# A change to a kernel

A Trainium2 kernel in Tile. Each change is traced through the code before it is run; then its result is given, and at the end why.

## The inputs

From the reference program:

~~~python
D_MODEL = 1024
BATCH = 1
SEQ = 512
DEPTH = 2
HEAD_DIM = 64
D_FF = 2816
D_PLE = 256
ATTN_Q_HEADS = 8
ATTN_KV_HEADS = 2
ATTN_GROUP = ATTN_Q_HEADS // ATTN_KV_HEADS
WINDOW = 128
ROPE_THETA = 500000.0
ROPE_DIM = HEAD_DIM // 4
MLSTM_HEADS = 4
MLSTM_CHUNK = 64
MLSTM_CONV = 4
GATE_CAP = 15.0
RWKV_HEADS = 4
RWKV_W_RANK = 64
RWKV_A_RANK = 64
RWKV_G_RANK = 128
RWKV_GN_EPS = 64e-5
NORM_EPS = 1e-6
NEG_INF = -1e30
ATTN_W = ATTN_Q_HEADS * HEAD_DIM
KV_W = ATTN_KV_HEADS * HEAD_DIM
MLSTM_W = MLSTM_HEADS * HEAD_DIM
RWKV_W = RWKV_HEADS * HEAD_DIM
D_MIX = ATTN_W + MLSTM_W + RWKV_W
ATTN_COLS = ATTN_W + 2 * KV_W
MLSTM_COLS = 4 * MLSTM_W + 2 * MLSTM_HEADS
RWKV_COLS = 3 * RWKV_W + RWKV_W_RANK + RWKV_A_RANK + RWKV_G_RANK
D_IN = ATTN_COLS + MLSTM_COLS + RWKV_COLS
DEPTH_2 = 1
N_HEADS_A = 8
N_KV_A = 2
GQA_GROUP = N_HEADS_A // N_KV_A
N_HEADS_B = 8
WIDTH_A = N_HEADS_A * HEAD_DIM
WIDTH_B = N_HEADS_B * HEAD_DIM
KV_WIDTH_A = N_KV_A * HEAD_DIM
CONV_WIDTH = 3
def setup_inputs(seed=0):
    out = dict(first_inputs(seed))
    for name, value in second_inputs(seed + 1).items():
        if name != "x":
            out[name + "_2"] = value
    return out
def setup_inputs(seed=0):
    import zlib
    import numpy as np
    out = dict(_drawn_inputs(seed))
    spreads = {}
    factors = {'attn_sinks': 6.024,
     'mlstm_i_bias': 8.0,
     'rwkv_k_k': 7.556,
     'rwkv_ln_b': 5.182,
     'ln_ffn2_post': 2.792,
     'ln_ple_pre': 3.942,
     'qa_norm_g_2': 8.0,
     'ka_norm_g_2': 8.0,
     'qb_norm_g_2': 6.523,
     'kb_norm_g_2': 8.0,
     'outa_norm_g_2': 4.639,
     'outb_norm_g_2': 4.156,
     'norm2_g_2': 3.239,
     'conv_b_2': 8.0}
    for name, (base, spread) in spreads.items():
        noise = np.random.default_rng([zlib.crc32(name.encode()), seed]).standard_normal(out[name].shape)
        drawn = base * np.exp(spread * noise) if base else spread * noise
        out[name] = __import__('jax').numpy.asarray(drawn.astype(out[name].dtype))
    for name, factor in factors.items():
        out[name] = (out[name] * factor).astype(out[name].dtype)
    return out
~~~

## The kernel

This version passes the check below. Parts that the changes do not touch are left out, as marked.

~~~python
import math
from contextlib import ExitStack, contextmanager
import numpy as np
import concourse.bass as bass
import concourse.tile as tile
from concourse import mybir
F32 = mybir.dt.float32
F32R = mybir.dt.float32r
BF16 = mybir.dt.bfloat16
I32 = mybir.dt.int32
AF = mybir.ActivationFunctionType
ALU = mybir.AluOpType
AX = mybir.AxisListType
PSUM = bass.MemoryType.PSUM
S, D, DFF, DEPTH = 512, 1024, 2816, 2
NT, P = 4, 128
KD, KF = D // P, DFF // P
EPS = 1e-6
KAPPA = math.exp(-0.5)
NEG = -1e30
def _const_table():
    f = np.float32
# ... lines 23 to 26 left out
    same = (row // 64) == (col // 64)
# ... lines 28 to 41 left out
    c["invf"] = np.broadcast_to(np.tile(inv.astype(f), NT), (P, 8 * NT))
# ... lines 43 to 48 left out
    mult = (d <= 64).astype(int) + ((d <= 256) & (d % 4 == 0)) + (d % 16 == 0)
    c = {"dist": d, "lnm": np.where(mult > 0, np.log(np.maximum(mult, 1)), NEG)}
    tok = np.arange(S)
# ... lines 52 to 59 left out
def _offsets(table):
    off, o = {}, 0
    for k, v in table.items():
        off[k] = (o, v.shape[1])
        o += v.shape[1]
    return off, o
C_OFF, C_N = _offsets(CONST)
C2_OFF, C2_N = _offsets(CONST2)
PV_OFF, PV_N = _offsets({k: np.zeros((1, n)) for k, n in (
    ("mu", 8), ("w0", 2), ("a0", 2), ("kk", 2), ("ka", 2), ("rk", 2), ("conv", 16))})
RW_OFF, RW_N = _offsets({k: np.zeros((1, n)) for k, n in (
    ("lnw", 256), ("lnb", 256), ("mnorm", 256), ("sinks", 8), ("ib", 4), ("fb", 4))})
GAINS = ["ln_ffn1_pre", "ln_ffn1_post", "ln_mix_pre", "ln_mix_post", "ln_ffn2_pre", "ln_ffn2_post",
         "ln_ple_pre", "ln_ple_post"]
def lay_out(inp):
# ... lines 75 to 77 left out
    def chans(v):
        return v.reshape(-1, P).T
# ... lines 80 to 87 left out
    def t_chunks(w):
        return c(w.reshape(KD, P, -1, 256).transpose(2, 1, 0, 3))
    def n_chunks(w):
        return c(w.reshape(-1, P, w.shape[1]).transpose(1, 0, 2))
    def halves(w):
        return c(w.reshape(-1, P, 2, 512).transpose(2, 1, 0, 3))
    for l in range(DEPTH):
        for f in (1, 2):
            o[f"f{f}i{l}"] = t_chunks(a[f"w_ffn{f}_in"][l])
            o[f"f{f}o{l}"] = halves(a[f"w_ffn{f}_out"][l])
        w = a["w_in"][l]
        o[f"wr{l}"] = t_chunks(w[:, 1800:2824])
        o[f"wqk{l}"] = t_chunks(w[:, 768:1280])
        o[f"wa{l}"] = n_chunks(np.concatenate([w[:, 0:768], w[:, 1792:1800], w[:, 1280:1792]], axis=1))
        o[f"wo{l}"] = halves(a["w_out"][l])
        o[f"wg{l}"] = halves(a["w_ple_gate"][l])
        o[f"wp{l}"] = halves(a["w_ple_proj"][l])
# ... lines 105 to 110 left out
        o[f"rw{l}"] = c(np.concatenate(
            [a["rwkv_ln_w"][l], a["rwkv_ln_b"][l], a["mlstm_norm"][l], a["attn_sinks"][l],
             a["mlstm_i_bias"][l], a["mlstm_f_bias"][l]])[None])
    o["w2i"] = n_chunks(a["w_in_2"])
    o["w2o"] = halves(a["w_out_2"])
    o["w2u"] = t_chunks(a["w_up_2"])
    o["w2d"] = halves(a["w_down_2"])
# ... lines 118 to 120 left out
def staggered(gens, depth, lag):
    todo, live = list(gens), []
    since = lag
    while todo or live:
        if todo and len(live) < depth and (since >= lag or not live):
            live.append(todo.pop(0))
            since = 0
        for g in list(live):
            if next(g, live) is live:
                live.remove(g)
        since += 1
        yield
def weave(*streams):
    live = list(streams)
    while live:
        for s in list(live):
            for _ in range(s[1]):
                if next(s[0], live) is live:
                    live.remove(s)
                    break
class Kernel:
    def __init__(self, tc, io, out):
        self.tc, self.nc, self.io, self.out = tc, tc.nc, io, out
        self.turn = self.turn2 = 0
    def setup(self, es):
        tc, nc = self.tc, self.nc
        pool = lambda n, b, **k: es.enter_context(tc.tile_pool(name=n, bufs=b, **k))
        self.const = pool("const", 1)
        self.wr = pool("wr", 2)
        self.ws = pool("ws", 3)
        self.act = pool("act", 1)
        self.t4 = pool("t4", 7)
        self.t2 = pool("t2", 2)
        self.sg = pool("sg", 8)
        self.ps = pool("ps", 1, space=PSUM)
        self.ct = self.const.tile([P, C_N], F32, name="consts")
        nc.sync.dma_start(self.ct, self.io["consts"])
        self.x = self.const.tile([P, NT, D], F32, name="x")
        for t in range(NT):
            nc.sync.dma_start(self.x[:, t], self.io["x"][t * P:(t + 1) * P])
        self.mhalf = self.const.tile([P, 16], F32, name="mhalf")
        nc.gpsimd.memset(self.mhalf, -0.5)
    @contextmanager
    def phase(self, name):
        with self.tc.tile_pool(name="sm_" + name, bufs=1) as self.sm:
            with self.tc.tile_pool(name=name, bufs=1) as pool:
                yield pool
    def c(self, name):
        o, n = C_OFF[name]
        return self.ct[:, o:o + n]
    @property
    def ident(self):
        return self.c("ident")
    def bank(self, tag, shape=(P, 512)):
        return self.ps.tile(list(shape), F32, tag=tag, name="ps" + tag, bufs=2)
    def mm_ps(self, shape=(P, 512)):
        self.turn ^= 1
        return self.bank("AB"[self.turn], shape)
    def tr_ps(self, shape=(P, 512)):
        self.turn2 ^= 1
        return self.bank("CD"[self.turn2], shape)
    def gain(self, i):
        g = self.t4.tile([P, D], F32, tag="t4", name="gain")
        self.nc.gpsimd.dma_start(g, self.io["gains"][i].partition_broadcast(P))
        return g
    def small(self, n=1, tag=None):
        bufs = 4 if tag else 8
        tag = tag or f"s{n}"
        return self.sm.tile([P, n], F32, tag=tag, name=tag, bufs=bufs)
    def gsmall(self, n=1, tag="s1"):
        return self.sg.tile([P, n], F32, tag=tag, name=tag)
    def rsqrt(self, out, in_, scale, add):
        nc = self.nc
        n = in_.shape[-1]
        m = self.gsmall(tag="rs") if n == 1 else self.small(n, tag=f"rs{n}")
        nc.vector.tensor_scalar(m, in_, scale, add, ALU.mult, ALU.add)
        nc.gpsimd.tensor_tensor(out, m, self.mhalf[:, :n], ALU.pow)
    def split(self, h, l, src):
        self.nc.scalar.copy(h, src)
        self.nc.vector.tensor_sub(l, src, h.bitcast(F32))
    def split_w(self, src, shape):
        h = self.ws.tile(shape, F32R, tag="wh", name="wh")
        l = self.ws.tile(shape, F32R, tag="wl", name="wl")
        self.split(h, l, src)
        return h, l
    def mm3(self, out, a, b, start, stop):
        mm = self.nc.tensor.matmul
        mm(out, a[0], b[0], start=start, stop=False)
        mm(out, a[0], b[1], start=False, stop=False)
        mm(out, a[1], b[0], start=False, stop=stop)
    def norm_t(self, gain, pool=None):
        nc = self.nc
        pool = pool or self.act
        hi = pool.tile([P, KD, S], F32R, tag="xh", name="xh")
        lo = pool.tile([P, KD, S], F32R, tag="xl", name="xl")
        for t in range(NT):
            junk = self.t2.tile([P, D], BF16, tag="junk", name="junk", bufs=1)
            ssq = self.gsmall()
            nc.scalar.activation(junk, self.x[:, t], AF.Square, accum_out=ssq)
            r = self.gsmall()
            self.rsqrt(r, ssq, 1.0 / D, EPS)
            xn = self.t4.tile([P, D], F32, tag="t4", name="xn")
            nc.vector.scalar_tensor_tensor(xn, self.x[:, t], r, gain, ALU.mult, ALU.mult)
            for q in range(2):
                p = self.tr_ps((P, 4, P))
                for k in range(4):
                    nc.tensor.transpose(p[:, k], xn[:, (4 * q + k) * P:(4 * q + k + 1) * P], self.ident)
                self.split(hi[:, 4 * q:4 * q + 4, t * P:(t + 1) * P], lo[:, 4 * q:4 * q + 4, t * P:(t + 1) * P], p)
        return hi, lo
    def proj_t(self, xs, tiles, first=0):
        nc = self.nc
        hi, lo = xs
        raws = {}
        def piece(ch, half):
            if id(ch) not in raws:
                raws[id(ch)] = raw = self.wr.tile([P, KD, 256], F32, tag="raw", name="raw")
                nc.sync.dma_start(raw, ch)
            return self.split_w(raws[id(ch)][:, :, half * P:(half + 1) * P], [P, KD, P])
        todo = []
        for n, (ch, half, take) in enumerate(tiles):
            w, p = piece(ch, half), self.mm_ps()
            if n < first:
                todo.append((w, p, take))
                if n < first - 1:
                    continue
            else:
                todo = [(w, p, take)]
            cuts = [(0, 256), (256, 512)] if n < first else [(0, 512)]
            for a, b in cuts:
                for w, p, take in todo:
                    for k in range(KD):
                        self.mm3(p[:, a:b], (w[0][:, k], w[1][:, k]), (hi[:, k, a:b], lo[:, k, a:b]),
                                 k == 0, k == KD - 1)
                    if b == 512:
                        take(p)
            todo = []
    def proj_n(self, lhs, w, kn, take, n=512, group=4):
        nc = self.nc
        ps = [self.mm_ps((P, n)) for _ in range(NT)]
        k0 = 0
        while k0 < kn:
            nk = (kn - 1) % group + 1 if k0 == 0 else group
            raw = self.wr.tile([P, nk, n], F32, tag="raw", name="raw")
            nc.sync.dma_start(raw, w[:, k0:k0 + nk])
            ws = []
            for q in range(0, nk, 2):
                h, l = self.split_w(raw[:, q:q + 2], [P, min(2, nk - q), n])
                ws += [(h[:, i], l[:, i]) for i in range(min(2, nk - q))]
            for t in range(NT):
                for q in range(nk):
                    k = k0 + q
                    self.mm3(ps[t], lhs(k, t), ws[q], k == 0, k == kn - 1)
                if k0 + nk == kn:
                    take(t, ps[t])
            k0 += nk
    def post(self, gain, mul):
        nc = self.nc
        ya = [self.t4.tile([P, 2, 512], F32, tag="t4", name="ya") for _ in range(2)]
        sq = [self.gsmall(2, tag="ysq") for _ in range(NT)]
        def take(half):
            def f(t, p, src=None):
                cs = slice(512 * half, 512 * half + 512)
                junk = self.t2.tile([P, 512], BF16, tag="junk", name="junk", bufs=1)
                nc.scalar.activation(junk, p, AF.Square, accum_out=sq[t][:, half:half + 1])
                y0 = ya[t // 2][:, t % 2]
                y = y0 if half == 0 else self.t2.tile([P, 512], F32, tag="yb", name="yb")
                nc.vector.tensor_mul(y, p, gain[:, cs])
                if half == 1:
                    tot, r = self.gsmall(), self.gsmall()
                    nc.vector.tensor_add(tot, sq[t][:, 0:1], sq[t][:, 1:2])
                    self.rsqrt(r, tot, 1.0 / (D * mul * mul), EPS / (mul * mul))
                    for h, yy in ((0, y0), (1, y)):
                        xx = self.x[:, t, 512 * h:512 * h + 512]
                        nc.vector.scalar_tensor_tensor(xx, yy, r, xx, ALU.mult, ALU.add)
            return f
        return take
    def add_x(self, half):
        def f(t, p):
            xx = self.x[:, t, 512 * half:512 * half + 512]
            self.nc.vector.tensor_add(xx, p, xx)
        return f
    def ffn_out(self, pool, g, w, take):
        def lhs_of():
            have = {}
            def lhs(k, t):
                if k not in have:
                    h = pool.tile([P, S], F32R, tag="gh", name="gh", bufs=5)
                    l = pool.tile([P, S], F32R, tag="gl", name="gl", bufs=5)
                    self.split(h, l, g[:, k])
                    have[k] = (h, l)
                h, l = have[k]
                return h[:, t * P:(t + 1) * P], l[:, t * P:(t + 1) * P]
            return lhs
        for half in range(2):
            self.proj_n(lhs_of(), w[half], KF, take(half))
    def ffn(self, l, f):
        nc, io = self.nc, self.io
        base = 8 * l + (0 if f == 1 else 4)
        with self.phase(f"ffn{l}{f}") as pool:
            xs = self.norm_t(self.gain(base))
            gpost = self.gain(base + 1)
            g = pool.tile([P, KF, S], F32, name="g")
            w = io[f"f{f}i{l}"]
            chunks = [w[i] for i in range(22)]
            sl = {}
            def gate(m):
                def take(p):
                    nc.scalar.activation(g[:, m], p, AF.Silu)
                return take
            def up(m):
                def take(p):
                    nc.vector.tensor_mul(g[:, m], p, g[:, m])
                return take
            tiles = []
            for m in range(KF):
                tiles += [(chunks[m // 2], m % 2, gate(m)), (chunks[11 + m // 2], m % 2, up(m))]
            self.proj_t(xs, tiles, first=3)
            self.ffn_out(pool, g, io[f"f{f}o{l}"], self.post(gpost, 0.5))
    def ple(self, l):
        nc, io = self.nc, self.io
        with self.phase(f"ple{l}") as pool:
            pt = pool.tile([P, 2, S], F32, name="pt")
            nc.sync.dma_start(pt, io["pt"][l])
            ph = pool.tile([P, 2, S], F32R, name="ph")
            pl = pool.tile([P, 2, S], F32R, name="pl")
            self.split(ph, pl, pt)
            pr = pool.tile([P, NT, D], F32, name="pr")
            tok = lambda t: slice(t * P, (t + 1) * P)
            def keep(half):
                def f(t, p):
                    nc.scalar.copy(pr[:, t, 512 * half:512 * half + 512], p)
                return f
            for half in range(2):
                self.proj_n(lambda k, t: (ph[:, k, tok(t)], pl[:, k, tok(t)]), io[f"wp{l}"][half], 2, keep(half))
            hi, lo = self.norm_t(self.gain(8 * l + 6), pool)
            gpost = self.gain(8 * l + 7)
            post = self.post(gpost, 1.0)
            def gate(half):
                def f(t, p):
                    sg = pool.tile([P, 512], F32, tag="sg", name="sg", bufs=2)
                    nc.scalar.activation(sg, p, AF.Sigmoid)
                    yy = pr[:, t, 512 * half:512 * half + 512]
                    nc.vector.tensor_mul(yy, sg, yy)
                    post(half)(t, yy)
                return f
            for half in range(2):
                self.proj_n(lambda k, t: (hi[:, k, tok(t)], lo[:, k, tok(t)]), io[f"wg{l}"][half], KD, gate(half))
    def rope_tables(self):
        self.cos = self.const.tile([P, NT, 8], F32, name="cos")
        self.sin = self.const.tile([P, NT, 8], F32, name="sin")
        with self.phase("rope"):
            self.rope_tables_()
    def rope_tables_(self):
        nc = self.nc
        n = NT * 8
        pi = self.sm.tile([P, NT], I32, tag="posi", name="posi", bufs=1)
        nc.sync.dma_start(pi, self.io["pos"])
        pf = self.sm.tile([P, NT], F32, tag="posf", name="posf", bufs=1)
        nc.vector.tensor_copy(pf, pi)
        ang = self.sm.tile([P, NT, 8], F32, tag="ang", name="ang", bufs=1)
        nc.vector.tensor_tensor(ang, pf.unsqueeze(2).to_broadcast([P, NT, 8]),
                                self.c("invf").rearrange("p (t j) -> p t j", t=NT), ALU.mult)
        cnt = self.sm.tile([P, NT, 8], F32, tag="cnt", name="cnt", bufs=1)
        magic = 1.5 * 2.0 ** 23
        def parts(value, bits, lsb, steps):
            out, rest = [], value
            for _ in range(steps):
                q = math.floor(rest / 2.0 ** lsb)
                out.append(q * 2.0 ** lsb)
                rest -= q * 2.0 ** lsb
                lsb -= bits
            return out
# ... lines 393 to 407 left out
    def mix(self, l):
        nc, io, tc = self.nc, self.io, self.tc
        V, A, T, G = nc.vector, nc.scalar, nc.tensor, nc.gpsimd
        tok = lambda t: slice(t * P, (t + 1) * P)
        with self.phase(f"mix{l}") as pool:
            tl = lambda name, shape, dt=F32: pool.tile(list(shape), dt, tag=name, name=name)
# ... lines 414 to 419 left out
            def vec(name, i=0):
                o, _ = PV_OFF[name]
                return pv[:, o + i:o + i + 1]
            def row(name):
                o, n = RW_OFF[name]
                return rows[:, o:o + n]
# ... lines 426 to 428 left out
            V.tensor_scalar(hb, pv[:, PV_OFF["w0"][0]:PV_OFF["w0"][0] + 4], 0.5, None, ALU.mult)
            oka = tl("oka", [P, 2])
            V.tensor_scalar(oka, pv[:, PV_OFF["ka"][0]:PV_OFF["ka"][0] + 2], -1.0, 1.0, ALU.mult, ALU.add)
            xs = self.norm_t(self.gain(8 * l + 2))
            u = {}
            X = {}
            for pair in (("xwa", "xg"), ("cs", "a"), ("kk", "t1")):
                x2 = self.t4.tile([P, 2, S], F32, tag="t4", name="x2")
                X[pair[0]], X[pair[1]] = x2[:, 0], x2[:, 1]
            def shift(mt, tag):
                def take(p):
                    t = X[tag] if tag in X else tl(tag, [P, S])
                    A.activation(t, p, AF.Copy, scale=omu[:, mt:mt + 1])
                    V.scalar_tensor_tensor(t[:, 1:], p[:, 0:S - 1], vec("mu", mt), t[:, 1:], ALU.mult, ALU.add)
                    u[mt] = t
                return take
# ... lines 445 to 447 left out
            VN = self.t4.tile([P, NT, 256], F32, tag="t4", name="VN")
            def shift_v(i):
                def take(p):
                    shift(4 + i, "t1")(p)
                    q = self.bank("D", (P, NT, P))
                    for t in range(NT):
                        T.transpose(q[:, t], u[4 + i][:, tok(t)], self.ident)
                    A.copy(VN[:, :, i * P:(i + 1) * P], q)
                return take
# ... lines 457 to 471 left out
            PL = tl("PL", [P, 2, 8])
            bon = tl("bon", [P, 2, 8])
            ab = []
            for i in range(2):
# ... lines 476 to 503 left out
                rst = self.t2.tile([2, S], F32, tag="t2", name="rst")
# ... lines 505 to 526 left out
            def take_kv(t, p):
                A.copy(qk[t][:, 512:640], p[:, 0:128])
                A.copy(va[:, t], p[:, 128:256])
                V.tensor_copy(iff[:, t], p[:, 256:264])
            def take_vo(t, p):
                v1 = vo[t][:, 0:260].rearrange("p (h d) -> p h d", h=4)
                G.memset(v1[:, :, 64:65], 1.0)
                A.copy(v1[:, :, 0:64], p[:, 0:256].rearrange("p (h d) -> p h d", h=4))
                o = vo[t][:, 260:516]
                A.activation(o, p[:, 256:512], AF.Tanh, scale=0.5)
                V.tensor_scalar(o, o, 0.5, 0.5, ALU.mult, ALU.add)
# ... lines 538 to 541 left out
            def take_conv(j, tag):
                def take(p):
                    c = X[tag]
                    wv = lambda tap: vec("conv", 4 * tap + j)
                    A.activation(c, p, AF.Copy, scale=wv(3))
                    for tap in (2, 1, 0):
                        s = 3 - tap
                        V.scalar_tensor_tensor(c[:, s:], p[:, 0:S - s], wv(tap), c[:, s:], ALU.mult, ALU.add)
                    th = self.t2.tile([P, S], F32, tag="t2", name="th")
                    A.activation(th, c, AF.Tanh, scale=0.5)
                    V.scalar_tensor_tensor(c, th, 1.0, c, ALU.add, ALU.mult)
                    conv[j] = c
# ... lines 554 to 559 left out
            def group(t):
                tag = "AB"[t % 2]
                reg = self.act.tile([P, 8, 4, P], F32, tag=("xh", "xl")[t % 2], name="reg")
# ... lines 563 to 567 left out
                par = lambda ap, e: ap.rearrange("p (i e) n -> p e i n", e=2)[:, e]
                def grams(e, *pairs):
                    p = self.bank(tag, (P, len(pairs), 2, P))
                    for n, (a, b) in enumerate(pairs):
                        for i in range(2):
                            T.matmul(p[:, n, i], hd[2 * i + e][a], hd[2 * i + e][b])
                    return p
# ... lines 575 to 591 left out
                BK = pool.tile([P, 2, 256], F32, tag="BK", name="BK", bufs=2)
# ... lines 593 to 628 left out
                AU = Mt
                A.copy(AU, p)
                yield
                QT = Zz[:, 0:2]
# ... lines 633 to 639 left out
                GT, HH = Nn[:, 0:2], Nn[:, 2:4]
# ... lines 641 to 655 left out
                for c in range(2):
# ... lines 657 to 660 left out
                    new = pool.tile([P, 2, 64], F32, tag="state", name="state", bufs=4)
# ... lines 662 to 675 left out
                y = pool.tile([P, 4, 64], F32, tag="yn", name="yn", bufs=2)
# ... lines 677 to 699 left out
                jk = self.sm.tile([P, 4, 64], F32, tag="jk", name="jk", bufs=2)
# ... lines 701 to 714 left out
                z = pool.tile([P, 2, 2, P], F32R, tag=f"g{t}", name="yr")
                self.split(z[:, 0], z[:, 1], q)
                yr[t] = z
            ya, ym = [], []
            weave((staggered([group(t) for t in range(NT)], 2, 17), 2),
                  (self.sliding(pool, qk, va, row("sinks"), ya), 1),
                  (self.mlstm(pool, X, conv, vo, iff, row, ym), 1))
            gpost = self.gain(8 * l + 3)
            post = self.post(gpost, 1.0)
            def lhs2(k, t):
                src, j = (ya[t], k) if k < 4 else (ym[t], k - 4) if k < 6 else (yr[t], k - 6)
                return src[:, 0, j], src[:, 1, j]
            for half in range(2):
                self.proj_n(lhs2, io[f"wo{l}"][half], KD, post(half))
    def _bon(self, bon, t):
        b = self.small(4, tag="bon4")
        self.nc.vector.tensor_copy(b.rearrange("p (i h) -> p i h", i=2), bon[:, :, 2 * t:2 * t + 2])
        return b.unsqueeze(2).to_broadcast([P, 4, 64])
    def sliding(self, pool, qk, va, sinks, out):
        nc = self.nc
        V, A, T, G = nc.vector, nc.scalar, nc.tensor, nc.gpsimd
        kt = [self.t4.tile([P, 2, S], F32R, tag="t4", name="kt") for _ in range(2)]
        for t in range(NT):
# ... lines 738 to 741 left out
            tmp = [self.sm.tile([P, 10, 8], F32, tag=f"rp{j}", name="rp", bufs=1) for j in range(3)]
# ... lines 743 to 748 left out
            qs = self.ws.tile([P, 8, 2, 64], F32, tag="wh", name="qs")
# ... lines 750 to 753 left out
            ks = self.t2.tile([P, 2, 2, 2, 64], F32, tag="t2", name="ks")
# ... lines 755 to 765 left out
            qT = self.ws.tile([P, 8, P], F32R, tag="wl", name="qT")
# ... lines 767 to 777 left out
            for half in range(2):
                Pt = self.ws.tile([P, 4, 256], F32, tag="wh", name="Pt")
# ... lines 780 to 800 left out
            for half in range(2):
# ... lines 802 to 806 left out
                for j in range(2):
# ... lines 808 to 811 left out
                    PT = self.ws.tile([P, 2, 2, P], F32, tag="wl", name="PT")
# ... lines 813 to 826 left out
            y = self.t2.tile([P, 8, 64], F32, tag="t2", name="ay")
# ... lines 828 to 831 left out
            z = pool.tile([P, 2, 4, P], F32R, tag=f"qk{t}", name="ya")
# ... lines 833 to 835 left out
    def mlstm(self, pool, X, conv, vo, iff, row, out):
        nc = self.nc
        V, A, T, G = nc.vector, nc.scalar, nc.tensor, nc.gpsimd
        sm = lambda tag, shape: self.sm.tile(shape, F32, tag=tag, name=tag, bufs=1)
# ... lines 840 to 843 left out
        A.activation(gi, gi, AF.Tanh, scale=1.0 / 15)
        V.tensor_scalar(gi, gi, 15.0, None, ALU.mult)
        A.activation(gf, gf, AF.Tanh, scale=1.0 / 15)
        e, wv, lw = sm("ge", [P, NT, 4]), sm("gw", [P, NT, 4]), sm("gl", [P, NT, 4])
        A.activation(e, gf, AF.Exp, scale=-15.0)
# ... lines 849 to 858 left out
        Gr, ar, Mr = X["xwa"][0:4], X["xg"][0:4], pool.tile([4, S], F32, tag="mM", name="mM")
        ones = self.t2.tile([4, S], F32, tag="t2", name="ones")
# ... lines 861 to 865 left out
        A.activation(Gr, Gr, AF.Exp, scale=-1.0)
        V.tensor_scalar(Mr, Mr, -1.0, None, ALU.mult)
        ac, em = sm("mac", [P, NT, 4]), sm("mem", [P, NT, 4])
        for src, dst in ((ar, ac), (Gr, em)):
# ... lines 870 to 874 left out
        hm = self.t4.tile([P, NT, 256], F32, tag="t4", name="hm")
        for h in range(4):
# ... lines 877 to 882 left out
            for j in range(NT):
                n = S - j * P
                es = self.ws.tile([P, 2, S], F32, tag="wh" if j % 2 else "wl", name="es")
                E, W = es[:, 0, 0:n], es[:, 1, 0:n]
# ... lines 887 to 906 left out
        for t in range(NT):
            jk = self.sm.tile([P, 4, 64], F32, tag="jk", name="jk", bufs=2)
# ... lines 909 to 920 left out
            z = pool.tile([P, 2, 2, P], F32R, tag=f"vo{t}", name="ym")
# ... lines 922 to 924 left out
    def block2(self):
        nc, io, tc = self.nc, self.io, self.tc
        V, A, T, G = nc.vector, nc.scalar, nc.tensor, nc.gpsimd
        tok = lambda t: slice(t * P, (t + 1) * P)
        with self.phase("b2") as pool:
            tl = lambda name, shape, dt=F32: pool.tile(list(shape), dt, tag=name, name=name)
            c2 = tl("c2", [P, C2_N])
            nc.sync.dma_start(c2, io["consts2"])
            cc = lambda n: c2[:, C2_OFF[n][0]:C2_OFF[n][0] + C2_OFF[n][1]]
            hg = tl("hg", [P, 256])
            nc.gpsimd.dma_start(hg, io["hg2"][0].partition_broadcast(P))
            xs = self.norm_t(self.gain(16))
            lhs = lambda k, t: (xs[0][:, k, tok(t)], xs[1][:, k, tok(t)])
            w = io["w2i"]
            qa = [tl(f"qa{t}", [P, 512]) for t in range(NT)]
            kv = [tl(f"kv{t}", [P, 256]) for t in range(NT)]
            qb = [tl(f"qb{t}", [P, 512]) for t in range(NT)]
            kb = [tl(f"kb{t}", [P, 512]) for t in range(NT)]
            vb = [tl(f"vb{t}", [P, 512]) for t in range(NT)]
            def head_norm(x, gi, n):
                jk = self.t2.tile([P, n, 64], F32, tag="t2", name="hj")
                A.activation(jk, x, AF.Square)
                s, r = self.small(n, tag="hns"), self.small(n, tag="hnr")
                V.tensor_reduce(s, jk, AX.X, ALU.add)
                self.rsqrt(r, s, 1.0 / 64, EPS)
                V.tensor_tensor(x, x, r.unsqueeze(2).to_broadcast([P, n, 64]), ALU.mult)
                V.tensor_tensor(x, x, hg[:, gi * 64:gi * 64 + 64].unsqueeze(1).to_broadcast([P, n, 64]), ALU.mult)
            def rope(x, t, n):
                cb = cc("axc")[:, t * 64:t * 64 + 64].unsqueeze(1).to_broadcast([P, n, 64])
                sb = cc("axs")[:, t * 64:t * 64 + 64]
                tmp = self.t2.tile([P, n, 64], F32, tag="t2", name="hr")
# ... lines 956 to 964 left out
            hv = lambda ap: ap.rearrange("p (h d) -> p h d", d=64)
            def take_q(dst, gi, rp):
                def take(t, p):
                    A.copy(dst[t], p)
                    head_norm(hv(dst[t]), gi, 8)
                    if rp:
                        rope(hv(dst[t]), t, 8)
                return take
            def take_kv(t, p):
                A.copy(kv[t], p)
                head_norm(hv(kv[t][:, 0:128]), 1, 2)
                rope(hv(kv[t][:, 0:128]), t, 2)
# ... lines 977 to 981 left out
            def stack_q(q, h):
                qT = pool.tile([P, S], F32R, tag="qT", name="qT", bufs=2)
                p = self.tr_ps((P, NT, P))
                for t in range(NT):
                    qs = self.sm.tile([P, 2, 64], F32, tag="qs", name="qs", bufs=4)
                    src = q[t][:, h * 64:(h + 1) * 64]
                    A.activation(qs[:, 0].bitcast(F32R), src, AF.Copy, scale=0.125)
                    V.scalar_tensor_tensor(qs[:, 1], src, 0.125, qs[:, 0], ALU.mult, ALU.subtract)
                    T.transpose(p[:, t], qs.rearrange("p a d -> p (a d)"), self.ident)
                A.copy(qT, p.rearrange("p t n -> p (t n)"))
                return qT
            def stack_k(k, h, out):
                for v in range(2):
                    p = self.tr_ps((P, NT, P))
                    for t in range(NT):
                        src = k[t][:, h * 64:(h + 1) * 64]
                        ks = self.sm.tile([P, 2, 64], F32, tag=f"ks{v}{t}", name="ks", bufs=2)
# ... lines 999 to 1007 left out
            def attend(qT, kT, v_of, bias, take):
                for t in range(NT):
# ... lines 1010 to 1012 left out
                    Pt = self.ws.tile([P, S], F32, tag="wh", name="Pt")
# ... lines 1014 to 1027 left out
                    PT = self.ws.tile([P, NT, P], F32, tag="wl", name="PT")
# ... lines 1029 to 1036 left out
            og = self.gain(18)
            kT = [self.t4.tile([P, 2, S], F32R, tag="t4", name="kT") for _ in range(2)]
# ... lines 1039 to 1043 left out
                def take(t, o, rec, h=h):
                    V.tensor_scalar(qa[t][:, h * 64:(h + 1) * 64], o, rec, None, ALU.mult)
                attend(qT, kT[g], lambda j: kv[j][:, 128 + g * 64:192 + g * 64], None, take)
            for h in range(8):
                bias = self.t4.tile([P, 896], F32, tag="t4", name="bias")
                V.scalar_tensor_tensor(bias, cc("dist"), -(2.0 ** -(h + 1.0)), cc("lnm"), ALU.mult, ALU.add)
                kTb = self.t4.tile([P, 2, S], F32R, tag="t4", name="kTb")
                stack_k(kb, h, kTb)
                qT = stack_q(qb, h)
                def take(t, o, rec, h=h):
                    V.tensor_scalar(qb[t][:, h * 64:(h + 1) * 64], o, rec, None, ALU.mult)
                attend(qT, kTb, lambda j: vb[j][:, h * 64:(h + 1) * 64], bias, take)
            ys = []
            for n, src in enumerate((qa, qb)):
                zz = self.act.tile([P, 2, NT, 4, P], F32R, tag=("xh", "xl")[n], name="zz")
                ys.append(zz)
                for t in range(NT):
                    junk = self.t2.tile([P, 512], BF16, tag="junk", name="junk", bufs=1)
# ... lines 1062 to 1066 left out
                    for j in range(4):
                        T.transpose(p[:, j], src[t][:, j * P:(j + 1) * P], self.ident)
                    self.split(zz[:, 0, t], zz[:, 1, t], p)
            for half in range(2):
                self.proj_n(lambda k, t: (ys[k // 4][:, 0, t, k % 4], ys[k // 4][:, 1, t, k % 4]),
                            io["w2o"][half], KD, self.add_x(half))
        with self.phase("ffn2") as pool:
            cv = pool.tile([P, 4, 44], F32, name="cv")
            nc.sync.dma_start(cv, io["cv2"].rearrange("p (j m) -> p j m", j=4))
            xs = self.norm_t(self.gain(17))
            g = pool.tile([P, KF, S], F32, name="g")
            chunks = [io["w2u"][i] for i in range(22)]
            def conv(c, p, m):
                A.activation(c, p, AF.Identity, scale=cv[:, 1, m:m + 1], bias=cv[:, 3, m:m + 1])
                V.scalar_tensor_tensor(c[:, 1:], p[:, 0:S - 1], cv[:, 0, m:m + 1], c[:, 1:], ALU.mult, ALU.add)
                V.scalar_tensor_tensor(c[:, 0:S - 1], p[:, 1:], cv[:, 2, m:m + 1], c[:, 0:S - 1], ALU.mult, ALU.add)
            def gate(m):
                def take(p):
                    conv(g[:, m], p, m)
                    A.activation(g[:, m], g[:, m], AF.Gelu_apprx_tanh)
                return take
            def up(m):
                def take(p):
                    c = self.t2.tile([P, S], F32, tag="t2", name="cup")
                    conv(c, p, 22 + m)
                    V.tensor_mul(g[:, m], c, g[:, m])
                return take
            tiles = []
            for m in range(KF):
                tiles += [(chunks[m // 2], m % 2, gate(m)), (chunks[11 + m // 2], m % 2, up(m))]
            self.proj_t(xs, tiles, first=3)
            self.ffn_out(pool, g, io["w2d"], self.add_x)
    def store(self):
        for t in range(NT):
            self.nc.sync.dma_start(self.out[t * P:(t + 1) * P], self.x[:, t])
    def run(self, plan=None):
        with ExitStack() as es:
            self.setup(es)
            if plan is None:
                plan = [("rope_tables",)]
                for l in range(DEPTH):
                    plan += [("ffn", l, 1), ("mix", l), ("ffn", l, 2), ("ple", l)]
                plan += [("block2",)]
            for name, *args in plan:
                getattr(self, name)(*args)
            self.store()
def kernel(**inputs):
    import concourse.bacc as bacc
    from concourse.bass_utils import run_bass_kernel_spmd
    arrays = lay_out(inputs)
    nc = bacc.Bacc("TRN2", target_bir_lowering=False, num_devices=1)
    io = {k: nc.dram_tensor(k, v.shape, mybir.dt.from_np(v.dtype), kind="ExternalInput").ap()
          for k, v in arrays.items()}
    out = nc.dram_tensor("out", (S, D), F32, kind="ExternalOutput").ap()
    with tile.TileContext(nc) as tc:
        Kernel(tc, io, out).run()
    r = run_bass_kernel_spmd(nc, [arrays], core_ids=[0])
    return np.asarray(r.results[0]["out"]).reshape(1, S, D)
~~~

## The check

Each version is built for the chip and then run in the instruction-level simulator with its race detector on. The run must end, and the outputs must be finite and agree with the reference within bounds. A version can fail by a data race, a semaphore race, a deadlock, NaN or inf, wrong values, a read of memory that it has not written, or a refusal by the build. The simulator fills memory that was never written with NaN and refuses most reads of bytes that still belong to an earlier tile. Tile gives a tile its slot at its first write; tiles of one tag take their slots in the order in which the code first writes them, while other ready work may be reordered; a deadlock over slots is found when the kernel is built. The race detector takes semaphore waits and drains, with what follows from them, as order. Queue order serves between TensorE's matmuls and transposes, except in the row-tile case below; on another engine it does not order a compute instruction's write after an earlier compute instruction's read, whatever the distance. It also counts as data races, when nothing orders them, two engines on one PSUM bank and 32-partition quadrant, reads included; two matmuls from different row tiles of one tiling mode into one bank and quadrant; and two Pool instructions in which different Q7 cores both read or both write the same 16 partitions, the cores being counted from each operand's start partition. A wait on an engine's compute instruction covers its earlier compute instructions. Most reads of SBUF or PSUM bytes last written under another tensor's name are refused, padding included.

## Change 1, to the kernel above

~~~diff
--- before.py
+++ after.py
@@ -94,14 +94,14 @@
     for l in range(DEPTH):
         for f in (1, 2):
             o[f"f{f}i{l}"] = t_chunks(a[f"w_ffn{f}_in"][l])
-            o[f"f{f}o{l}"] = halves(a[f"w_ffn{f}_out"][l])
+            o[f"f{f}o{l}"] = n_chunks(a[f"w_ffn{f}_out"][l])
         w = a["w_in"][l]
         o[f"wr{l}"] = t_chunks(w[:, 1800:2824])
         o[f"wqk{l}"] = t_chunks(w[:, 768:1280])
         o[f"wa{l}"] = n_chunks(np.concatenate([w[:, 0:768], w[:, 1792:1800], w[:, 1280:1792]], axis=1))
         o[f"wo{l}"] = halves(a["w_out"][l])
-        o[f"wg{l}"] = halves(a["w_ple_gate"][l])
-        o[f"wp{l}"] = halves(a["w_ple_proj"][l])
+        o[f"wg{l}"] = n_chunks(a["w_ple_gate"][l])
+        o[f"wp{l}"] = n_chunks(a["w_ple_proj"][l])
         o[f"lora{l}"] = c(np.concatenate([
             np.concatenate([a["rwkv_w_up"][l], a["rwkv_a_up"][l]], axis=0), a["rwkv_g_up"][l]], axis=1))
         o[f"pv{l}"] = c(np.concatenate(
@@ -112,9 +112,9 @@
             [a["rwkv_ln_w"][l], a["rwkv_ln_b"][l], a["mlstm_norm"][l], a["attn_sinks"][l],
              a["mlstm_i_bias"][l], a["mlstm_f_bias"][l]])[None])
     o["w2i"] = n_chunks(a["w_in_2"])
-    o["w2o"] = halves(a["w_out_2"])
+    o["w2o"] = n_chunks(a["w_out_2"])
     o["w2u"] = t_chunks(a["w_up_2"])
-    o["w2d"] = halves(a["w_down_2"])
+    o["w2d"] = n_chunks(a["w_down_2"])
     o["cv2"] = c(np.concatenate([chans(a["conv_w_2"][j]) for j in range(3)] + [chans(a["conv_b_2"])], axis=1))
     o["hg2"] = c(np.concatenate([a["qa_norm_g_2"], a["ka_norm_g_2"], a["qb_norm_g_2"], a["kb_norm_g_2"]])[None])
     return o
@@ -141,7 +141,8 @@
 class Kernel:
     def __init__(self, tc, io, out):
         self.tc, self.nc, self.io, self.out = tc, tc.nc, io, out
-        self.turn = self.turn2 = 0
+        self.order = list("ABCD")
+        self.rings = {}
     def setup(self, es):
         tc, nc = self.tc, self.nc
         pool = lambda n, b, **k: es.enter_context(tc.tile_pool(name=n, bufs=b, **k))
@@ -151,7 +152,7 @@
         self.act = pool("act", 1)
         self.t4 = pool("t4", 7)
         self.t2 = pool("t2", 2)
-        self.sg = pool("sg", 8)
+        self.sg = pool("sg", 4)
         self.ps = pool("ps", 1, space=PSUM)
         self.ct = self.const.tile([P, C_N], F32, name="consts")
         nc.sync.dma_start(self.ct, self.io["consts"])
@@ -171,14 +172,18 @@
     @property
     def ident(self):
         return self.c("ident")
-    def bank(self, tag, shape=(P, 512)):
-        return self.ps.tile(list(shape), F32, tag=tag, name="ps" + tag, bufs=2)
+    def ring(self, **rings):
+        for name, tags in rings.items():
+            self.rings[name] = [0, list(tags)]
+    def bank(self, ring, shape=(P, 512)):
+        r = self.rings[ring]
+        tag = r[1][r[0] % len(r[1])]
+        r[0] += 1
+        return self.ps.tile(list(shape), F32, tag=tag, name=f"ps{ring}", bufs=2)
     def mm_ps(self, shape=(P, 512)):
-        self.turn ^= 1
-        return self.bank("AB"[self.turn], shape)
+        return self.bank("mm", shape)
     def tr_ps(self, shape=(P, 512)):
-        self.turn2 ^= 1
-        return self.bank("CD"[self.turn2], shape)
+        return self.bank("tr", shape)
     def gain(self, i):
         g = self.t4.tile([P, D], F32, tag="t4", name="gain")
         self.nc.gpsimd.dma_start(g, self.io["gains"][i].partition_broadcast(P))
@@ -215,9 +220,9 @@
         lo = pool.tile([P, KD, S], F32R, tag="xl", name="xl")
         for t in range(NT):
             junk = self.t2.tile([P, D], BF16, tag="junk", name="junk", bufs=1)
-            ssq = self.gsmall()
+            ssq = self.gsmall(tag="xss")
             nc.scalar.activation(junk, self.x[:, t], AF.Square, accum_out=ssq)
-            r = self.gsmall()
+            r = self.gsmall(tag="xr")
             self.rsqrt(r, ssq, 1.0 / D, EPS)
             xn = self.t4.tile([P, D], F32, tag="t4", name="xn")
             nc.vector.scalar_tensor_tensor(xn, self.x[:, t], r, gain, ALU.mult, ALU.mult)
@@ -273,6 +278,58 @@
                 if k0 + nk == kn:
                     take(t, ps[t])
             k0 += nk
+    def proj_n8(self, lhs, w, kn, take, pairs, pool, last=4, group=3):
+        nc = self.nc
+        ps = []
+        for pair in pairs:
+            self.ring(one=pair)
+            ps.append([self.bank("one"), self.bank("one")])
+        self.order = list(pairs)
+        groups, k0 = [], 0
+        while k0 < kn:
+            nk = min(group, kn - last - k0) or last
+            groups.append((k0, nk))
+            k0 += nk
+        raw = None
+        for k0, nk in groups:
+            ws = []
+            for q in range(nk):
+                k = k0 + q
+                if k % 2 == 0:
+                    raw = self.wr.tile([P, 2, D], F32, tag="raw", name="raw")
+                    nc.sync.dma_start(raw, w[:, k:k + 2])
+                if k0 + nk == kn:
+                    h, l = pool(2 * q), pool(2 * q + 1)
+                    self.split(h, l, raw[:, k % 2])
+                else:
+                    h, l = self.split_w(raw[:, k % 2], [P, D])
+                ws.append((h, l))
+            for t in range(NT):
+                for half in range(2):
+                    cs = slice(512 * half, 512 * half + 512)
+                    for q in range(nk):
+                        k = k0 + q
+                        self.mm3(ps[t][half], lhs(k, t), (ws[q][0][:, cs], ws[q][1][:, cs]), k == 0, k == kn - 1)
+                if k0 + nk == kn:
+                    take(t, ps[t])
+    def post8(self, gain, mul):
+        nc = self.nc
+        def take(t, p):
+            sq, tot, r = self.gsmall(2, tag="ysq"), self.gsmall(tag="ytot"), self.gsmall(tag="yr")
+            y = self.t4.tile([P, 2, 512], F32, tag="t4", name="yb")
+            for half in range(2):
+                junk = self.t2.tile([P, 512], BF16, tag="junk", name="junk", bufs=1)
+                nc.scalar.activation(junk, p[half], AF.Square, accum_out=sq[:, half:half + 1])
+                nc.vector.tensor_mul(y[:, half], p[half], gain[:, 512 * half:512 * half + 512])
+            nc.vector.tensor_add(tot, sq[:, 0:1], sq[:, 1:2])
+            self.rsqrt(r, tot, 1.0 / (D * mul * mul), EPS / (mul * mul))
+            xx = self.x[:, t]
+            nc.vector.scalar_tensor_tensor(xx, y.rearrange("p a n -> p (a n)"), r, xx, ALU.mult, ALU.add)
+        return take
+    def add_x8(self, t, p):
+        for half in range(2):
+            xx = self.x[:, t, 512 * half:512 * half + 512]
+            self.nc.vector.tensor_add(xx, p[half], xx)
     def post(self, gain, mul):
         nc = self.nc
         ya = [self.t4.tile([P, 2, 512], F32, tag="t4", name="ya") for _ in range(2)]
@@ -294,51 +351,49 @@
                         nc.vector.scalar_tensor_tensor(xx, yy, r, xx, ALU.mult, ALU.add)
             return f
         return take
-    def add_x(self, half):
-        def f(t, p):
-            xx = self.x[:, t, 512 * half:512 * half + 512]
-            self.nc.vector.tensor_add(xx, p, xx)
-        return f
-    def ffn_out(self, pool, g, w, take):
-        def lhs_of():
-            have = {}
-            def lhs(k, t):
-                if k not in have:
-                    h = pool.tile([P, S], F32R, tag="gh", name="gh", bufs=5)
-                    l = pool.tile([P, S], F32R, tag="gl", name="gl", bufs=5)
-                    self.split(h, l, g[:, k])
-                    have[k] = (h, l)
-                h, l = have[k]
-                return h[:, t * P:(t + 1) * P], l[:, t * P:(t + 1) * P]
-            return lhs
-        for half in range(2):
-            self.proj_n(lhs_of(), w[half], KF, take(half))
+    def ffn_banks(self):
+        a, b, c, d = self.order
+        self.ring(tr=a, mm=b + c)
+        return [a, d, b, c]
+    def ffn_out(self, pool, g, w, take, pairs):
+        have = {}
+        def lhs(k, t):
+            if k not in have:
+                h = pool.tile([P, S], F32R, tag="gh", name="gh", bufs=5)
+                l = pool.tile([P, S], F32R, tag="gl", name="gl", bufs=5)
+                self.split(h, l, g[k // 2][:, k % 2])
+                have[k] = (h, l)
+            h, l = have[k]
+            return h[:, t * P:(t + 1) * P], l[:, t * P:(t + 1) * P]
+        self.proj_n8(lhs, w, KF, take, pairs, lambda i: pool.tile([P, D], F32R, tag=f"g{i}", name="wx"))
     def ffn(self, l, f):
         nc, io = self.nc, self.io
         base = 8 * l + (0 if f == 1 else 4)
         with self.phase(f"ffn{l}{f}") as pool:
+            pairs = self.ffn_banks()
             xs = self.norm_t(self.gain(base))
             gpost = self.gain(base + 1)
-            g = pool.tile([P, KF, S], F32, name="g")
+            g = [pool.tile([P, 2, S], F32, tag=f"g{j}", name="g") for j in range(KF // 2)]
             w = io[f"f{f}i{l}"]
             chunks = [w[i] for i in range(22)]
-            sl = {}
             def gate(m):
                 def take(p):
-                    nc.scalar.activation(g[:, m], p, AF.Silu)
+                    nc.scalar.activation(g[m // 2][:, m % 2], p, AF.Silu)
                 return take
             def up(m):
                 def take(p):
-                    nc.vector.tensor_mul(g[:, m], p, g[:, m])
+                    nc.vector.tensor_mul(g[m // 2][:, m % 2], p, g[m // 2][:, m % 2])
                 return take
             tiles = []
             for m in range(KF):
                 tiles += [(chunks[m // 2], m % 2, gate(m)), (chunks[11 + m // 2], m % 2, up(m))]
             self.proj_t(xs, tiles, first=3)
-            self.ffn_out(pool, g, io[f"f{f}o{l}"], self.post(gpost, 0.5))
+            self.ffn_out(pool, g, io[f"f{f}o{l}"], self.post8(gpost, 0.5), pairs)
     def ple(self, l):
         nc, io = self.nc, self.io
         with self.phase(f"ple{l}") as pool:
+            a, b, c, d = self.order
+            self.ring(tr=a, mm=b)
             pt = pool.tile([P, 2, S], F32, name="pt")
             nc.sync.dma_start(pt, io["pt"][l])
             ph = pool.tile([P, 2, S], F32R, name="ph")
@@ -346,25 +401,29 @@
             self.split(ph, pl, pt)
             pr = pool.tile([P, NT, D], F32, name="pr")
             tok = lambda t: slice(t * P, (t + 1) * P)
-            def keep(half):
-                def f(t, p):
-                    nc.scalar.copy(pr[:, t, 512 * half:512 * half + 512], p)
-                return f
-            for half in range(2):
-                self.proj_n(lambda k, t: (ph[:, k, tok(t)], pl[:, k, tok(t)]), io[f"wp{l}"][half], 2, keep(half))
-            hi, lo = self.norm_t(self.gain(8 * l + 6), pool)
+            raw = self.wr.tile([P, 2, D], F32, tag="raw", name="raw")
+            nc.sync.dma_start(raw, io[f"wp{l}"])
+            wp = [self.split_w(raw[:, k], [P, D]) for k in range(2)]
+            for t in range(NT):
+                for half in range(2):
+                    cs = slice(512 * half, 512 * half + 512)
+                    p = self.mm_ps()
+                    for k in range(2):
+                        self.mm3(p, (ph[:, k, tok(t)], pl[:, k, tok(t)]), (wp[k][0][:, cs], wp[k][1][:, cs]),
+                                 k == 0, k == 1)
+                    nc.scalar.copy(pr[:, t, cs], p)
+            hi, lo = self.norm_t(self.gain(8 * l + 6))
             gpost = self.gain(8 * l + 7)
-            post = self.post(gpost, 1.0)
-            def gate(half):
-                def f(t, p):
+            post = self.post8(gpost, 1.0)
+            def gate(t, p):
+                for half in range(2):
                     sg = pool.tile([P, 512], F32, tag="sg", name="sg", bufs=2)
-                    nc.scalar.activation(sg, p, AF.Sigmoid)
+                    nc.scalar.activation(sg, p[half], AF.Sigmoid)
                     yy = pr[:, t, 512 * half:512 * half + 512]
                     nc.vector.tensor_mul(yy, sg, yy)
-                    post(half)(t, yy)
-                return f
-            for half in range(2):
-                self.proj_n(lambda k, t: (hi[:, k, tok(t)], lo[:, k, tok(t)]), io[f"wg{l}"][half], KD, gate(half))
+                post(t, [pr[:, t, 0:512], pr[:, t, 512:1024]])
+            self.proj_n8(lambda k, t: (hi[:, k, tok(t)], lo[:, k, tok(t)]), io[f"wg{l}"], KD, gate, [b, c, d, a],
+                         lambda i: pool.tile([P, D], F32R, tag=f"e{i}", name="wx"), last=4)
     def rope_tables(self):
         self.cos = self.const.tile([P, NT, 8], F32, name="cos")
         self.sin = self.const.tile([P, NT, 8], F32, name="sin")
@@ -429,6 +488,8 @@
             V.tensor_scalar(hb, pv[:, PV_OFF["w0"][0]:PV_OFF["w0"][0] + 4], 0.5, None, ALU.mult)
             oka = tl("oka", [P, 2])
             V.tensor_scalar(oka, pv[:, PV_OFF["ka"][0]:PV_OFF["ka"][0] + 2], -1.0, 1.0, ALU.mult, ALU.add)
+            b0, b1, b2, b3 = self.order
+            self.ring(tr=b0, mm=b1 + b2 + b0, D=b3)
             xs = self.norm_t(self.gain(8 * l + 2))
             u = {}
             X = {}
@@ -716,6 +777,8 @@
                 self.split(z[:, 0], z[:, 1], q)
                 yr[t] = z
             ya, ym = [], []
+            self.ring(A=b1, B=b2, C=b0, D=b3, mm=b0 + b3 + b1 + b2)
+            self.order = [b0, b3, b1, b2]
             weave((staggered([group(t) for t in range(NT)], 2, 17), 2),
                   (self.sliding(pool, qk, va, row("sinks"), ya), 1),
                   (self.mlstm(pool, X, conv, vo, iff, row, ym), 1))
@@ -933,14 +996,19 @@
             cc = lambda n: c2[:, C2_OFF[n][0]:C2_OFF[n][0] + C2_OFF[n][1]]
             hg = tl("hg", [P, 256])
             nc.gpsimd.dma_start(hg, io["hg2"][0].partition_broadcast(P))
+            b0, b1, b2, b3 = self.order
+            self.ring(tr=b0, mm=b1 + b2 + b3)
             xs = self.norm_t(self.gain(16))
             lhs = lambda k, t: (xs[0][:, k, tok(t)], xs[1][:, k, tok(t)])
             w = io["w2i"]
             qa = [tl(f"qa{t}", [P, 512]) for t in range(NT)]
             kv = [tl(f"kv{t}", [P, 256]) for t in range(NT)]
             qb = [tl(f"qb{t}", [P, 512]) for t in range(NT)]
-            kb = [tl(f"kb{t}", [P, 512]) for t in range(NT)]
-            vb = [tl(f"vb{t}", [P, 512]) for t in range(NT)]
+            kb, vb = [], []
+            for j in range(2):
+                for n, dst in (("kb", kb), ("vb", vb)):
+                    two = tl(f"{n}{j}", [P, 2, 512])
+                    dst += [two[:, 0], two[:, 1]]
             def head_norm(x, gi, n):
                 jk = self.t2.tile([P, n, 64], F32, tag="t2", name="hj")
                 A.activation(jk, x, AF.Square)
@@ -1034,6 +1102,7 @@
                     for j in range(NT):
                         T.matmul(o, PT[:, j], v_of(j), start=j == 0, stop=j == NT - 1)
                     take(t, o, rec)
+            self.ring(tr=b0, mm=b1 + b2, D=b3)
             og = self.gain(18)
             kT = [self.t4.tile([P, 2, S], F32R, tag="t4", name="kT") for _ in range(2)]
             for g in range(2):
@@ -1067,14 +1136,19 @@
                     for j in range(4):
                         T.transpose(p[:, j], src[t][:, j * P:(j + 1) * P], self.ident)
                     self.split(zz[:, 0, t], zz[:, 1, t], p)
-            for half in range(2):
-                self.proj_n(lambda k, t: (ys[k // 4][:, 0, t, k % 4], ys[k // 4][:, 1, t, k % 4]),
-                            io["w2o"][half], KD, self.add_x(half))
+            def room(i):
+                if i < 4:
+                    return pool.tile([P, D], F32R, tag=("kb0", "kb1", "vb0", "vb1")[i], name="wx")
+                return self.t4.tile([P, D], F32R, tag="t4", name="wx")
+            self.proj_n8(lambda k, t: (ys[k // 4][:, 0, t, k % 4], ys[k // 4][:, 1, t, k % 4]),
+                         io["w2o"], KD, self.add_x8, [b1, b2, b3, b0], room)
         with self.phase("ffn2") as pool:
             cv = pool.tile([P, 4, 44], F32, name="cv")
             nc.sync.dma_start(cv, io["cv2"].rearrange("p (j m) -> p j m", j=4))
+            pairs = self.ffn_banks()
             xs = self.norm_t(self.gain(17))
-            g = pool.tile([P, KF, S], F32, name="g")
+            g = [pool.tile([P, 2, S], F32, tag=f"g{j}", name="g") for j in range(KF // 2)]
+            gm = lambda m: g[m // 2][:, m % 2]
             chunks = [io["w2u"][i] for i in range(22)]
             def conv(c, p, m):
                 A.activation(c, p, AF.Identity, scale=cv[:, 1, m:m + 1], bias=cv[:, 3, m:m + 1])
@@ -1082,20 +1156,20 @@
                 V.scalar_tensor_tensor(c[:, 0:S - 1], p[:, 1:], cv[:, 2, m:m + 1], c[:, 0:S - 1], ALU.mult, ALU.add)
             def gate(m):
                 def take(p):
-                    conv(g[:, m], p, m)
-                    A.activation(g[:, m], g[:, m], AF.Gelu_apprx_tanh)
+                    conv(gm(m), p, m)
+                    A.activation(gm(m), gm(m), AF.Gelu_apprx_tanh)
                 return take
             def up(m):
                 def take(p):
                     c = self.t2.tile([P, S], F32, tag="t2", name="cup")
                     conv(c, p, 22 + m)
-                    V.tensor_mul(g[:, m], c, g[:, m])
+                    V.tensor_mul(gm(m), c, gm(m))
                 return take
             tiles = []
             for m in range(KF):
                 tiles += [(chunks[m // 2], m % 2, gate(m)), (chunks[11 + m // 2], m % 2, up(m))]
             self.proj_t(xs, tiles, first=3)
-            self.ffn_out(pool, g, io["w2d"], self.add_x)
+            self.ffn_out(pool, g, io["w2d"], self.add_x8, pairs)
     def store(self):
         for t in range(NT):
             self.nc.sync.dma_start(self.out[t * P:(t + 1) * P], self.x[:, t])
~~~

### Trace

1. Hunks in order.
 - `lay_out`: `f{f}o`, `wg`, `wp`, `w2o`, `w2d` go from `halves` to `n_chunks`, giving [P, rows/128, 1024]. `wo` keeps `halves`.
 - `__init__`, `ring`, `bank`, `mm_ps`, `tr_ps`: PSUM tags come from named rings over A to D, two buffers each.
 - `setup`: `sg` goes from 8 to 4 buffers.
 - `norm_t`: small tags `xss`, `xr`.
 - `proj_n8`, `post8`, `add_x8` are new: eight accumulator banks, both output halves in one pass.
 - `ffn_out`, `ffn`: `g` becomes eleven [P,2,S] tiles; `wx` reuses tags `g0` to `g7`.
 - `ple`: direct `wp` loop, `norm_t` in `act`, `wx` in `e0` to `e7`.
 - `mix`: rings before `norm_t` and before `weave`.
 - `block2`: rings, paired `kb`/`vb`, `room`, `proj_n8`.
 - `ffn2`: `g` split, `add_x8`.

2. Layout against loads. `n_chunks` makes `w_ffn_out` [128, 22, 1024], and `w[:, k:k+2]` is [128, 2, 1024], matching `raw` [P, 2, D] (8 KiB, the same as [P, KD, 256]). `wp` has 256 rows, so [128, 2, 1024] fills `raw` whole. `w2o` and `wg` have 8 chunks. `wo` is still read as `io[f"wo{l}"][half]` by `proj_n`, and it stayed in `halves`. Shapes agree at every reader.

3. Group loop. `nk = min(group, kn - last - k0) or last`. For kn=22: k0=0,3,6,9,12,15 give 3 each; k0=18 gives min(3,0)=0, hence 4; k0 becomes 22. For kn=8: 3, then min(3,1)=1, then 0 so 4. Every k is met once. Raw is fetched at even k and kept across groups: k=2 loads chunks 2 and 3, and k=3, the first of the next group, reads `raw[:, 1]`. At the last group k=18 (or 4) is even, so it loads afresh. The start flag is at k=0 and the stop at kn-1, each in its own bank per (t, half).

4. Can the weight slots lock? Groups of three use three `wh` and three `wl`, with `ws` at 3. The split for k=3 needs the slot of k=0, which is freed by the t=3 matmuls of group 0. Those need only k=0..2 and their own banks, whose earlier users are coded before them. No wait points forward. `raw` has two slots; the third (k=4) waits for the split of k=1, which is earlier. Closed.

5. `gh`/`gl`, five buffers. The group 15..17 holds three; 18 and 19 take the other two; 20 and 21 wait for the t=3 matmuls of 15..17. The last group needs four live out of five. First writes come at t=0, half 0, with q rising, so code order is k order. At half 1 and t=1..3 `have` returns the stored pair. Closed.

6. Does `wx` overwrite live `g` data? i runs 0..7, tags `g0` to `g7`, holding channel chunks 0..15. The last group reads chunks 18..21, in `g9` and `g10`, which are not reused; chunks 16 and 17 are in `g8`. The splits of chunks 0..15 lie in earlier groups, so the old tiles' releases depend on nothing in the last group. Both tile shapes are 4096 bytes. `split` writes all 1024 columns of h and l before a matmul reads them. No stale bytes are read.

7. PSUM in `ffn`. With order [A,B,C,D]: tr=A, mm=B,C, pairs [A,D,B,C]. `proj_t` with `first=3` draws B,C,B, then C and so on: at most three live of four. `proj_n8` calls `self.ring(one=pair)` and takes both slots of each letter, 8 in all. Slots are assigned at first write: t=0 writes A, free after the transposes; t=2 and t=3 wait for the last `take` calls of `proj_t`, which do not need the accumulators. The rest is program order. `take(t)` reads t's banks while PE writes t+1's, which are other banks; ACT Square and DVE multiply on the same bank share one tile, which Tile serialises. As the Trainium skill's PSUM page warns that same-bank, same-quadrant accesses collide, this serialisation is what matters, and it is by tile, so renaming tags leaves it intact.

8. `order` after that is [A,D,B,C]. In `mix`: b0=A, b1=D, b2=B, b3=C; tr=A, mm=D,B,A, D ring=C. Can sharing A between tr and mm lock? `norm_t`'s transposes are all coded before any mm tile, so an mm tile on A only waits for transposes and their splits, none of which needs `proj_t`. `proj_n` holds four of six: D,B,A,D. The next call's B,A,D,B wait only on earlier `take` calls. `shift_v` uses ring D, defined before it.

9. Around `weave`: A=b1, B=b2, C=b0, D=b3 are four distinct letters, two slots each, the same partition as the fixed tags before. Parts of the generators and of lines 457 to 526 are left out, so use of `tr_ps` there cannot be checked. After it mm=b0,b3,b1,b2 gives `proj_n` one bank of each per half, eight over both. `order` is set to match.

10. `ple`: order (a,b,c,d), tr=a, mm=b; eight `wp` results cycle through two slots, each freed by `nc.scalar.copy(pr[:, t, cs], p)`. Then pairs [b,c,d,a]. Space: the pool drops xh and xl, 2 x 16384 bytes, and gains e0..e7, 8 x 4096; the sum is unchanged, and `act` existed already. `gate` finishes both halves of `pr` before `post`, and the values equal the old per-half product.

11. `post8` operands: Square accumulates into `sq[:, half:half+1]`, and both columns are written before `tensor_add`. `tensor_mul` has one PSUM input (or none in `ple`). The final `scalar_tensor_tensor` is [P,1024] on SBUF, in place on x with equal indices. t4 needs gpost and y tiles, below seven.

12. `sg` at 4. Does `post` in `mix` starve? `sq` needs four `ysq` tiles live across both halves, exactly four. `tot` and `r` take two of four `s1` slots per t and are freed in order. `norm_t` uses one each of `xss`, `xr`, `rs` per t. Adding three one-column tags while halving buffers leaves the pool near its old size. Uses in `attend` and lines 1062 to 1066 are not printed; no shortage is visible.

13. `block2` `room`: i=0..3 take kb0, kb1, vb0, vb1, and i=4..7 four t4 slots. The views `two[:, 0]` and `two[:, 1]` keep t order: kb = kb0/0, kb0/1, kb1/0, kb1/1. Head 7 is the last reader of kb and vb, coded before `proj_n8`, whose lhs is `zz` in `act`. t4: `og`, the last `bias`, `kTb` and both `kT` are read earlier, so four slots come free. Gain 17 is coded later and waits at worst for matmuls. Rings: tr=b0, mm=b1,b2, D=b3, pairs [b1,b2,b3,b0] are all distinct.

14. `ffn2`: `gm(m)` replaces `g[:, m]` at every printed use; `self.add_x8` takes (t, p) as `proj_n8` calls it; `add_x` has no remaining printed caller.

15. Weighing: no fault follows from the printed lines. The riskiest new access is `wx` written over `g0` to `g7` while the projection still runs; it is closed by `self.split(h, l, g[k // 2][:, k % 2])` having consumed chunks 0..15 in earlier groups. The remaining doubt is slot pressure (two-slot `tr`, four-slot `sg`) in lines left out, which would show as a deadlock at build. The forecast is a pass.

Verdict before the run: it passes the check (chance of passing: 82 in 100).

### Result

The version passed the check.

## Why change 1 passed

A near version deadlocked:

~~~text
DeadlockException: Deadlock detected!
Tile raw_5600 (needed by I-5601, InstDMACopy from kernel.py::269) is waiting for a slot of tag 'raw' (without tag= or offset=, a tile's tag is its name) of pool 'wr' (bufs=2); all of that tag's slots are held by raw_5468, raw_5526.
Tile psD_b4_3744 (needed by I-3745, InstMatmult from kernel.py::955) is waiting for a slot of tag 'b4' of pool 'ps' (bufs=1); all of that tag's slots are held by psD_b4_3737.
Tile es_3828 (needed by I-3829, InstTensorTensor from kernel.py::950) is waiting for a slot of tag 'wh' of pool 'ws' (bufs=3); all of that tag's slots are held by Pt_3767, Pt_3820, es_3775.
[cut]
~~~

From that version to this one:

~~~diff
--- before.py
+++ after.py
@@ -142,5 +142,5 @@
     def __init__(self, tc, io, out):
         self.tc, self.nc, self.io, self.out = tc, tc.nc, io, out
-        self.order = [("b0", "b1"), ("b2", "b3"), ("b4", "b5"), ("b6", "b7")]
+        self.order = list("ABCD")
         self.rings = {}
     def setup(self, es):
@@ -180,5 +180,5 @@
         tag = r[1][r[0] % len(r[1])]
         r[0] += 1
-        return self.ps.tile(list(shape), F32, tag=tag, name=f"ps{ring}_{tag}", bufs=1)
+        return self.ps.tile(list(shape), F32, tag=tag, name=f"ps{ring}", bufs=2)
     def mm_ps(self, shape=(P, 512)):
         return self.bank("mm", shape)
@@ -282,6 +282,6 @@
         nc = self.nc
         ps = []
-        for pr in pairs:
-            self.ring(one=pr)
+        for pair in pairs:
+            self.ring(one=pair)
             ps.append([self.bank("one"), self.bank("one")])
         self.order = list(pairs)
~~~

The place most likely to break is the `weave` in `mix`, where `group`, `sliding` and `mlstm` interleave; the printed lines show the last two sharing the `wh` and `wl` slots of `ws`. `self.ring(A=b1, B=b2, C=b0, D=b3, ...)` gives four distinct letters, and `bank` returns `self.ps.tile(list(shape), F32, tag=tag, name=f"ps{ring}", bufs=2)`. Each letter thus has two slots, as in the parent's `bank`; a new tile takes whichever slot frees first, and its tiles are first written in code order.

The near version split each letter into two tags of one slot. After the first `ffn` the order is (first, fourth, second, third) entry, so ring D is ("b4","b5"). Alternation binds every second tile to b4. The message shows this: `psD_b4_3744` waits for `b4` "(bufs=1)", held by `psD_b4_3737`, whatever b5's state, while `es_3828` waits for `wh`, held by two `Pt` and one `es`. Likely the holder's release depends on a `wh` consumer behind the waiting matmul, closing a cycle; the message is cut and the loop lines are left out. `raw_5600` is likely a follower.

The rule, from the message and the `bank` line: a tile waits for a slot of its own tag only. The build found it, so nothing reached a chip.

The trace in hindsight. The forecast was right. Step 9 came nearest, with "two slots each, the same partition as the fixed tags before", but it did not say that either slot of a letter may serve the next tile, and step 15 ranked `wx` over `g0` to `g7` above it. Step 12 is false: "Adding three one-column tags" should be four, namely `xss`, `xr`, `ytot` and `yr`; the sizing conclusion is unaffected. Step 8's letters "D,B,A,D" rest on how many ring draws precede, in `mix` lines left out; steps 9, 12 and 13 also lean on unprinted lines, the last for `og`'s readers. The pass settles, for the simulator, the doubts about two-slot `tr` and four-buffer `sg`.

To carry over. When PSUM tiles are re-tagged for several interleaved streams, check whether a pair of banks stays one tag with two buffers or becomes two one-buffer tags, since a tile waits only for its own tag's slot even when a sibling bank is free.
